# A change to a kernel

A Trainium2 kernel in Tile. Each change is traced through the code before it is run; then its result is given, and at the end why.

## The inputs

From the reference program:

~~~python
D_MODEL = 1024
BATCH = 1
SEQ = 512
DEPTH = 1
LN_EPS = 1e-5
RMS_EPS = 1e-6
GLA_HEADS = 4
GLA_DK = D_MODEL // 2
GLA_DV = D_MODEL
GLA_HK = GLA_DK // GLA_HEADS
GLA_HV = GLA_DV // GLA_HEADS
GLA_GATE_RANK = 16
GLA_TAU = 16.0
GLA_CHUNK = 64
MLA_HEADS = 8
MLA_Q_RANK = 384
MLA_KV_RANK = 256
MLA_NOPE = 128
MLA_ROPE = 64
MLA_V = 128
MLA_QK = MLA_NOPE + MLA_ROPE
ROPE_THETA = 10000.0
Q_BLOCK = 128
D_FF = 4 * D_MODEL
N_BRANCH = 2
DEEPNORM_ALPHA = (2.0 * DEPTH) ** 0.25
DEEPNORM_BETA = (8.0 * DEPTH) ** -0.25
IN_SPLITS = (GLA_DK, GLA_DK, GLA_DV, GLA_DV, GLA_GATE_RANK, MLA_Q_RANK, MLA_KV_RANK + MLA_ROPE, N_BRANCH * D_MODEL)
D_IN = sum(IN_SPLITS)
kernel_name = 'hybrid_gla_mla_deepnorm_block'
~~~

The reference program's inputs, by name, type and shape:

~~~text
x: float32 [1, 512, 1024]
positions: int32 [1, 512]
ln_in_g: float32 [1024]
ln_in_b: float32 [1024]
w_in: float32 [1, 1024, 5840]
w_gla_a2: float32 [1, 16, 512]
b_gla_a2: float32 [1, 512]
gla_norm_g: float32 [1, 1024]
w_o_gla: float32 [1, 1024, 1024]
q_a_norm_g: float32 [1, 384]
w_q_b: float32 [1, 384, 1536]
kv_a_norm_g: float32 [1, 256]
w_kv_b: float32 [1, 256, 2048]
w_o_mla: float32 [1, 1024, 1024]
b_gate: float32 [1, 2048]
w_out: float32 [1, 1024, 1024]
ln1_g: float32 [1, 1024]
ln1_b: float32 [1, 1024]
w_ff1: float32 [1, 1024, 4096]
w_ff2: float32 [1, 4096, 1024]
ln2_g: float32 [1, 1024]
ln2_b: float32 [1, 1024]
~~~

## The kernel

This version passes the check below. Parts that the changes do not touch are left out, as marked.

~~~python
import math
from contextlib import ExitStack
import numpy as np
import concourse.bass as bass
import concourse.tile as tile
from concourse import mybir
from concourse._compat import with_exitstack
F32 = mybir.dt.float32
F32R = mybir.dt.float32r
BF = mybir.dt.bfloat16
I32 = mybir.dt.int32
U8 = mybir.dt.uint8
# ... lines 13 to 15 left out
P = 128
T = 512
D = 1024
NT = T // P
# ... lines 20 to 22 left out
GH = 4
HV = 256
# ... lines 25 to 28 left out
ROPE = 64
HQ = NOPE + ROPE
DFF = 4 * D
ALPHA = 2.0 ** 0.25
C_Q, C_K, C_V, C_R, C_A, C_G = 0, 512, 1024, 2048, 3072, 3792
# ... lines 34 to 36 left out
LKR = 656
# ... lines 38 to 46 left out
def tile_hybrid_block(ctx: ExitStack, tc: tile.TileContext, I, out, dbg=None):
# ... lines 48 to 50 left out
    pa = ctx.enter_context(tc.tile_pool(name="pa", bufs=32))
    pb = ctx.enter_context(tc.tile_pool(name="pb", bufs=22))
# ... lines 53 to 62 left out
    def A(shape, dt=F32, n="a"):
        tag, bufs = ("C", 8) if n in TAG_C else (n, TAG_W[n]) if n in TAG_W else ("A", 24)
        return pa.tile(shape, dt, tag=tag, bufs=bufs, name=nm(n))
    def B(shape, dt=F32, n="b"):
        return pb.tile(shape, dt, tag="B", name=nm(n))
# ... lines 68 to 72 left out
    def MM(n="mm"):
        return pm.tile([P, T], F32, tag="mm", name=nm(n))
# ... lines 75 to 79 left out
    vtt = nc.vector.tensor_tensor
    vts = nc.vector.tensor_scalar
    stt = nc.vector.scalar_tensor_tensor
    gtt = nc.gpsimd.tensor_tensor
    mm = nc.tensor.matmul
    def bcast_row(name):
        t = A([P, D], F32, "bc")
        src = I[name]
        nc.scalar.dma_start(t, bass.AP(tensor=src.tensor, offset=src.offset, ap=[[0, P], [1, D]]))
        return t
    def split(src, hi, lo, scale=None):
        if scale is None:
            act(hi, src, AF.Copy)
            return vtt(lo, src, f(hi), op=ALU.subtract)
        else:
            act(hi, src, AF.Copy, scale=scale)
            return stt(lo, src, scale, f(hi), op0=ALU.mult, op1=ALU.subtract)
# ... lines 97 to 100 left out
        for tt in tts:
# ... lines 102 to 113 left out
    stream = []
# ... lines 115 to 117 left out
    def plan(name, c0, n, k_lo=0, k_hi=None, heads=None, res=False, per=2, parts=1):
        w = I[name]
        K = w.shape[0] // P
        k_hi = K if k_hi is None else k_hi
        idx = []
        for k0 in range(k_lo, k_hi, per):
            nk = min(per, k_hi - k0)
            if heads is None:
                src = w.rearrange("(k p) n -> p k n", p=P)
                dmas = [(slice(0, nk), src[:, k0:k0 + nk, c0:c0 + n], None)]
            else:
                hw, h0, nh = heads
                src = w.rearrange("(k p) (h c) -> p k h c", p=P, c=hw)
                cw, np_ = n // nh // parts, n // parts
                dmas = [((kk, slice(i * np_, (i + 1) * np_)), src[:, k0 + kk, h0:h0 + nh, c0 + i * cw:c0 + (i + 1) * cw], cw)
                        for kk in range(nk) for i in range(parts)]
            idx.append(len(stream))
            stream.append({"dmas": dmas, "nk": nk, "n": n, "res": res})
        return {"idx": idx, "nk": k_hi - k_lo, "per": per}
# ... lines 137 to 150 left out
    def pump(i):
        fetch(i + 1 + DMA_AHEAD)
        while st["spl"] < min(len(stream), i + 2 + SPLIT_AHEAD):
# ... lines 154 to 156 left out
            nk, n = e["nk"], e["n"]
# ... lines 158 to 180 left out
    def spawn(g):
        active.append(g)
        return g
# ... lines 184 to 192 left out
    def finish(*gs):
        while any(g in active for g in gs):
            for g in list(active):
                if g in gs:
                    step(g)
    def part(x, i, c):
        return x[i][:, c] if isinstance(x, tuple) else x[:, i, c]
    def gemm_fm(pl, xs, n, evac, width=None, toks=slice(0, T), accs=None, guard=None):
        na = n // P
        accs = accs or [MM() for _ in range(na)]
        for k in range(pl["nk"]):
            hi, lo = weights(pl, k)
            xh, xl = part(xs[k], 0, toks), part(xs[k], 1, toks)
            first, last = k == 0, k == pl["nk"] - 1
            for a in range(na):
                c = slice(a * P, (a + 1) * P)
                o = accs[a][:, toks]
                mm(o, hi[:, c], xh, start=first, stop=False)
                mm(o, hi[:, c], xl, start=False, stop=False)
                mm(o, lo[:, c], xh, start=False, stop=last)
            if not last:
                tick(width)
        if guard:
            guard()
        if evac is not None:
# ... lines 218 to 223 left out
    def gemm_tm(pls, xs, n, evac, width=None, tts=range(NT), guard=None, ks=None, accs=None, new=None, fine=False):
        accs = {} if accs is None else accs
        ticks = [0]
        share = n <= 256 and len(pls) == 1 and len(tts) == NT
        nk = pls[0]["nk"]
        for k in ks or range(nk):
            ws = [weights(pl, k) for pl in pls]
            first, last = k == 0, k == nk - 1
            for tt in tts:
                c = slice(tt * P, (tt + 1) * P)
                xh, xl = xs[k][:, 0, c], xs[k][:, 1, c]
                for j, (hi, lo) in enumerate(ws):
                    if first:
                        if share and tt % 2:
                            accs[tt, j] = accs[tt - 1, j][:, 256:]
                        else:
                            accs[tt, j] = (new or MM)()
                    o = accs[tt, j][:, :n]
                    opens = first and not (share and tt % 2)
                    mm(o, xh, hi[:, :n], start=opens, stop=False, skip_group_check=share)
                    mm(o, xh, lo[:, :n], start=False, stop=False, skip_group_check=share)
                    mm(o, xl, hi[:, :n], start=False, stop=last, skip_group_check=share)
                ticks[0] += 1
                if fine is True or fine and ticks[0] % fine == 0:
                    tick(width)
            if not last and not fine:
                tick(width)
        if evac is None:
            return accs
        if guard:
            guard()
        todo = [(tt, j) for tt in tts for j in range(len(pls))]
        for i, (tt, j) in enumerate(todo):
            evac(tt, j, accs[tt, j])
            if i == len(todo) // 2 - 1:
                pump(pls[-1]["idx"][-1] + 1)
        tick(width)
    HOMES = "wwrawarawawawa"
    half = LAT // 2
    PL = {}
    for i in range(2):
        PL["lat", i] = plan("w_in", C_A + i * half, half, res=True)
# ... lines 266 to 289 stand in the diff
    FMO = (("11", 0), ("21", 1), ("t1", 2), ("22", 5), ("t2", 3), ("t3", 6), ("t4", 4))
    HELD = (("21", "f1"), ("21", "g0"), ("22", "g0"))
    ORDER = {"g0": ("11", "t1", "t2", "22", "t3", "21", "t4")}
    UNITS = {"g0": ("w_in", C_G, 2), "g1": ("w_in", C_G + D, 2), "f1": ("w_ff1", 3 * D, 2)}
    def plan_src(key, seq, homes):
        PL[key] = []
        for n, op in enumerate(seq):
            PL[key].append(len(stream))
            stream.append({"src": lambda q=(key, op): WQ[q], "nk": 2, "n": T, "res": False, "ahead": 2,
                           "home": homes[n % len(homes)]})
    def u_src(key, i, j, g):
        name, c0, gs = UNITS[key]
        src = I[name].rearrange("(k p) n -> p k n", p=P)
        c0 += (j * gs + g) * 256
        return src[:, i:8:2, c0:c0 + 256]
    def u_sum(key, a, to, g, x, new=None):
        src = WQ[key, (a, g)]
        t = WQ[key, (to, g)] = src if new is None else new
        with tc.issue_after(st["lo"].ins):
            vtt(t, src, x, op=ALU.add)
    def plan_unit(*seq):
        for key, op in seq:
            for g in range(UNITS[key][2]):
                PL[key, op, g] = len(stream)
                e = {"nk": 4, "n": 256, "res": False}
                if op[0] != "t" and (op, key) not in HELD:
                    e["dmas"] = [(slice(0, 4), u_src(key, int(op[0]) - 1, int(op[1]) - 1, g), None)]
                else:
                    e["src"] = lambda q=(key, (op, g)): WQ[q]
                    if key == "g0" and op in ("t1", "t2"):
                        e["ahead"], e["home"] = 2, "wr"[g]
                if op == ("t1" if key == "g0" else "22"):
                    e["post"] = lambda raw, q=(key, "t1", "t2", g): u_sum(*q, WQ[q[0], ("22", q[3])] if q[0] == "g0" else raw)
                    if key == "f1":
                        e["post2"] = lambda raw, q=(key, "12", "t3", g): u_sum(*q, raw)
                elif op == "t2":
                    e["post2" if key == "f1" else "post"] = lambda raw, q=(key, "t2", "t4", g): u_sum(*q, WQ[q[0], ("21", q[3])])
                stream.append(e)
    GATES = [("g0", op) for op in ORDER["g0"][:-1]] + [("g1", "11"), ("g0", "t4")] + [("g1", op) for op, _ in FMO[1:]]
    plan_unit(*GATES)
    plan_qr(0)
    PL["yg", 0] = plan("w_o_gla", 0, T)
    def plan_pair(pr):
        PL["qn", pr] = plan("w_q_b", 0, 2 * P, heads=(HQ, 2 * pr, 2))
        PL["kn", pr] = plan("w_kv_b", 0, 2 * P, heads=(2 * P, 2 * pr, 2))
        PL["mv", pr] = plan("w_kv_b", P, 2 * P, heads=(2 * P, 2 * pr, 2))
    plan_pair(0)
    plan_qr(1)
    PL["yg", 1] = plan("w_o_gla", T, T)
# ... lines 339 to 341 left out
    for mb in range(2):
        PL["ym", mb] = plan("w_o_mla", mb * T, T)
    for key in (("yg", 1), ("ym", 0), ("ym", 1)):
        for i in PL[key]["idx"]:
            stream[i]["fine"] = True
    def plan_zip(key, specs):
        pls = [{"idx": [], "nk": 8, "per": 2} for _ in specs]
        for k0 in range(0, 8, 2):
            for j, (name, c0, kb, res) in enumerate(specs):
                pls[j]["idx"] += plan(name, c0, T, kb + k0, kb + k0 + 2, res=res)["idx"]
        PL[key] = pls
    plan_zip("out", [("w_out", 0, 0, True), ("w_out", T, 0, True)])
    FC = 4
    F1 = [((0, 4), (4, 2), (6, 2))] + [tuple((b, 2) for b in range(0, 8, 2))] * 2 + [()]
# ... lines 356 to 358 left out
    for ci in range(FC):
        nb = 8
        for b, w in F1[ci]:
            PL["f1", ci, b] = plan("w_ff1", (fb + b) * P, w * P, res=(ci == 0 and b == 0), per=8 // w)
        if ci < FC - 1:
            plan_src(("f2", ci), [(op, hf) for op, hf, _ in WIN], HOMES)
# ... lines 365 to 368 left out
    def ln_rows(src, dst, mv, on_act=False, behind=None):
# ... lines 370 to 385 left out
    def ln_transpose(rows, g, b, outs, hf, alt=False, n="h0"):
# ... lines 387 to 407 left out
    hT = []
    def ln_in0():
        behind = None
        for tt in range(2):
            behind = ln_rows(xt[tt], xt[tt], mvin[:, tt, :], on_act=tt == 0, behind=behind)
        yield from ln_transpose(xt, g_in, b_in, hT, 0, alt=True)
# ... lines 414 to 418 left out
    for dst, c0, n in ((cb[:, :n0], 0, n0), (masks[:, T - P:], n0, P), (cb[:, n0:], n0 + P, 32)):
# ... lines 420 to 443 left out
        for tt in range(NT):
# ... lines 445 to 466 left out
        vtt(tmp, src, cs, op=ALU.mult)
# ... lines 468 to 472 left out
        def e(a, j, ps):
            if lat[a] is None:
                lat[a] = A([P, LAT], F32, "lat")
            if (a + i) % 2 == 0:
                nc.vector.tensor_copy(lat[a][:, i * half:(i + 1) * half], ps[:, :half])
            else:
                act(lat[a][:, i * half:(i + 1) * half], ps[:, :half], AF.Copy)
# ... lines 480 to 489 left out
    def rms_T(c0, n, g, outs, rest):
        ss = S([P, NT], F32, "ss")
        for tt in range(NT):
# ... lines 493 to 496 left out
        rs = S([P, NT], F32, "rs")
        gtt(rs, ss, mhalf[:, :NT], op=ALU.pow)
        yield
        for tt in range(NT):
            vts(lat[tt][:, c0:c0 + n], lat[tt][:, c0:c0 + n], rs[:, tt:tt + 1], None, op0=ALU.mult)
        yield
        for k in range(n // P):
            p = PX()
            for tt in range(NT):
                nc.tensor.transpose(p[:, tt * P:(tt + 1) * P], lat[tt][:, c0 + k * P:c0 + (k + 1) * P], ident)
            yield
            o = A([P, 2, T], F32R, "latT")
            split(p, o[:, 0, :], o[:, 1, :], scale=g[:, k:k + 1])
            outs.append(o)
            rest.append(DR([P, 2, T], "latd"))
            nc.sync.dma_start(rest[-1], f(o))
    t_ln = [None]
    def latents():
        p = PX()
        for tt in range(NT):
            nc.tensor.transpose(p[:16, tt * P:(tt + 1) * P], lat[tt][:, 0:16], ident)
        act(wa, wa2, AF.Copy)
        vtt(wa[64:80], wa2[64:80], f(wa[64:80]), op=ALU.subtract)
        act(aT, wa2, AF.Copy, scale=0.0)
        yield
        for i in (0, 2):
            act(aT[32 * i:32 * i + 16], p[:16, :], AF.Copy)
        at = B([16, T], F32, "at")
# ... lines 525 to 528 left out
        for h in range(GH):
            z = PX()
            mm(z, wa[:, h * P:(h + 1) * P], aT, start=True, stop=True)
# ... lines 532 to 534 left out
            vts(g, z, bga[:, h:h + 1], 0.0, op0=ALU.add, op1=ALU.min)
            azs.append(az)
            GL.append(g)
            if h % 2 == 1:
                yield
        with tc.issue_after(last.ins):
            for h in range(GH):
                last = act(azs[h], azs[h], AF.Exp, scale=-1.0)
        yield
        with tc.issue_after(last.ins):
            for h in range(GH):
                last = act(azs[h], azs[h], AF.Ln, bias=1.0)
        t_ln[0] = last
        for h in range(GH):
            gtt(GL[h], GL[h], azs[h], op=ALU.subtract)
        yield
    def latents2():
# ... lines 552 to 556 left out
        for tt in range(NT):
            src = lat[tt][:, LKR:LKR + ROPE]
            vtt(kt1[:, tt], src, cs2[:, tt], op=ALU.mult)
            vtt(kt2[:, tt, 0:32], src[:, 32:64], sn2[:, tt, 0:32], op=ALU.mult)
            vtt(kt2[:, tt, 32:64], src[:, 0:32], sn2[:, tt, 32:64], op=ALU.mult)
        vtt(kr, kt1, kt2, op=ALU.add)
        yield
        yield from rms_T(LKV, KVR, kvg, ckT, ckd)
        ckT.clear()
        KK = A([P, 2, T], F32R, "KK")
        nc.gpsimd.memset(f(KK[ROPE:, 1, :]), 0.0)
        p = PX()
        for tt in range(NT):
            nc.tensor.transpose(p[:ROPE, tt * P:(tt + 1) * P], kr[:, tt], ident)
        yield
        for i in range(2):
            act(KK[i * ROPE:(i + 1) * ROPE, 0, :], p[:ROPE], AF.Copy)
        vtt(KK[:ROPE, 1, :], p[:ROPE], f(KK[:ROPE, 0, :]), op=ALU.subtract)
        KKs.append(KK)
    def lr(t2, s):
        v = t2[:, 0, :]
# ... lines 578 to 619 stand in the diff
            for p in range(4):
                t = B([P, 2, 256], F32R, "xr")
# ... lines 622 to 638 stand in the diff
            if n + 1 < len(RW) and RW[n + 1][1] not in nat:
                x_load(RW[n + 1][1])
            if ph in nat:
                i, h = nat[ph]
                x = [tuple(hT[2 * p + i][:, w, 256 * h:256 * h + 256] for w in range(2)) for p in range(4)]
            else:
# ... lines 645 to 660 stand in the diff
                    if (hf, pp) in RT:
                        tick(None)
            if ph in (0, 3, 2):
                for t in range(2):
# ... lines 665 to 679 stand in the diff
    def gla_levels(h):
        qk = QK[h]
        QK[h] = None
        rp = A([P, 2, T], F32, "rp")
        act(rp[:, 1, :], GL[h], AF.Copy)
        nc.gpsimd.memset(rp[:, 0, :], 0.0)
        SD = B([P, NT, P], F32, "SD")
        SDf = SD.rearrange("p t i -> p (t i)")
        s128 = s256 = None
        def advance(s):
            Rv, Pv = pairs(rp[:, 0, :], s), pairs(rp[:, 1, :], s)
            n = T // (2 * s)
            gtt(Rv[:, :, 0, :], Rv[:, :, 0, :], Pv[:, :, 1, s - 1:s].to_broadcast([P, n, s]), op=ALU.add)
            gtt(Pv[:, :, 1, :], Pv[:, :, 1, :], Pv[:, :, 0, s - 1:s].to_broadcast([P, n, s]), op=ALU.add)
        def vec(s):
            E = B([P, T], F32, "E")
            for w in range(2):
                act(pairs(E, s)[:, :, w, :], pairs(rp[:, w, :], s)[:, :, w, :], AF.Exp, scale=1.0 / 16.0)
            M = B([P, T], F32, "M")
            vtt(pairs(M, s), pairs(E, s), lr(qk, s), op=ALU.mult)
# ... lines 700 to 702 left out
        def take(s, p):
            nonlocal s128, s256
            if s <= 64:
                n, m = 64 // s, rows(s)
                mk = lmask[:m, LEVELS.index(s), :].rearrange("p (n s) -> p n s", s=s)
# ... lines 708 to 711 left out
            elif s == 128:
                s128 = B([P, 2, 2, P], F32R, "s128")
                split(p[:, :256].rearrange("p (a b) -> p a b", b=P), s128[:, 0], s128[:, 1])
            else:
                s256 = A([P, 2, 2, 2 * P], F32R, "s256")
                split(p.rearrange("p (a b) -> p a b", b=256), s256[:, 0], s256[:, 1])
        q1 = B([P, NT, 64], F32, "q1")
        act(q1, pairs(rp[:, 1, :], 1)[:, :, 1, :], AF.Exp, scale=1.0 / 16.0)
        xs = [B([P, 2, 192], F32, "x1") for _ in range(2)]
        for i in range(2):
            t2 = slice(2 * i * P, 2 * (i + 1) * P)
            act(xs[i][:, :, :P], qk[:, 1, t2].rearrange("p (t i) -> p t i", i=P), AF.Copy)
            vtt(xs[i][:, :, P:], q1[:, 2 * i:2 * i + 2, :],
                qk[:, 1, t2].rearrange("p (t n two) -> p t n two", t=2, two=2)[:, :, :, 1], op=ALU.mult)
# ... lines 726 to 728 left out
        for i in range(2):
            p = PX()
            for t in range(2):
                c = slice((2 * i + t) * P, (2 * i + t + 1) * P)
                mm(p[:, t * 192:(t + 1) * 192], qk[:, 0, c], xs[i][:, t, :], start=True, stop=True)
            px1.append(p)
# ... lines 735 to 737 left out
        for i, p in enumerate(px1):
            pt = p[:, :384].rearrange("p (t c) -> p t c", c=192)
            d = SD[:, 2 * i:2 * i + 2, :]
            vtt(d, pt[:, :, :P], ident[:, None, :].to_broadcast([P, 2, P]), op=ALU.mult)
# ... lines 742 to 744 left out
        while s < T:
            p = PX()
            if s <= 64:
                for tt in range(NT):
                    c = slice(tt * P, (tt + 1) * P)
                    mm(p[:rows(s), tt * 64:(tt + 1) * 64].rearrange("p (n s) -> p n s", s=s),
                       M[:, tt * P:tt * P + rows(s)], pairs(M[:, c], s)[:, :, 1, :], start=True, stop=True)
            elif s == 128:
                for i in range(2):
                    mm(p[:, i * P:(i + 1) * P], M[:, 2 * i * P:(2 * i + 1) * P],
                       M[:, (2 * i + 1) * P:(2 * i + 2) * P], start=True, stop=True)
            else:
                for j in range(2):
                    mm(p[:, j * 256:(j + 1) * 256], M[:, j * P:(j + 1) * P], M[:, 256:], start=True, stop=True)
            if prev is not None:
                take(*prev)
            prev = (s, p)
            s *= 2
            if s < T:
                M = vec(s)
            yield
        sd = A([P, 2, NT, P], F32R, "sd")
        act(sd[:, 0], SD, AF.Copy)
        gtt(sd[:, 1], SD, f(sd[:, 0]), op=ALU.subtract)
        take(*prev)
# ... lines 770 to 776 stand in the diff
            if i == j:
                return sd[:, w, i, :]
# ... lines 779 to 785 stand in the diff
            if i % 2 == 0:
# ... lines 787 to 795 stand in the diff
                yield
        vts(ss, ss, 4.0 / HV, 4.0 * RMS_EPS, op0=ALU.mult, op1=ALU.add)
        rs = S([P, NT], F32, "grs")
        gtt(rs, ss, mhalf[:, :NT], op=ALU.pow)
        yield
# ... lines 801 to 807 stand in the diff
            p = PX()
            for tt in range(NT):
                nc.tensor.transpose(p[:, tt * P:(tt + 1) * P], og[tt // 2][:, tt % 2, kk * P:(kk + 1) * P], ident)
            yield
            o = A([P, 2, T], F32R, "ogT")
            split(p, o[:, 0, :], o[:, 1, :], scale=glg[:, k:k + 1])
            ogT[k] = o
    omT = [None] * MH
    STAG = 3
    QS = [None] * MH
    scale = HQ ** -0.5
    tabs = []
    def tables():
        tab = A([P, 2, T], F32, "tab")
        for i, (src, c0) in enumerate(((cs2, 0), (sn2, 32))):
            p, w = PX(), B([P, NT, 4, 32], F32, "tabw")
            act(w, src[:, :, None, c0:c0 + 32].to_broadcast([P, NT, 4, 32]), AF.Copy)
            for tt in range(NT):
                nc.tensor.transpose(p[:, tt * P:(tt + 1) * P], w[:, tt].rearrange("p a b -> p (a b)"), ident)
            act(tab[:, i], p, AF.Copy)
        tabs.append(tab)
    def mla_qr(g):
# ... lines 830 to 832 left out
        ps = []
        def ev_qr(a, p):
            ps.append(p)
# ... lines 836 to 839 left out
            for i, (x, y, op) in enumerate(((ps[0], ps[1], ALU.subtract), (ps[1], ps[0], ALU.add))):
                t1 = B([P, T], F32, "rt1")
                t2 = B([P, T], F32, "rt2")
                with tc.issue_after(st["lo"].ins):
                    vtt(t1, x, cos, op=ALU.mult)
                    vtt(t2, y, sin, op=ALU.mult)
                    vtt(t1, t1, t2, op=op)
                q2 = [B([P, T], F32R, "q2") for _ in range(2)]
                split(t1, *q2, scale=scale)
                parts.append(q2)
# ... lines 850 to 857 left out
    def mla_pair(pr):
# ... lines 859 to 861 left out
        def ev_v(a, j, ps):
            t = B([P, 2, 256], F32R, "mv")
            split(ps[:, :256], t[:, 0, :], t[:, 1, :])
            vt[a] = t
        def ev_n(dst, sc):
            def e(a, ps):
                dst[a] = A([P, 2, T], F32R, "qn")
                split(ps, dst[a][:, 0, :], dst[a][:, 1, :], scale=sc)
            return e
        gemm_fm(PL["qn", pr], qlT, 256, ev_n(qn, scale))
        gemm_fm(PL["kn", pr], ckT, 256, ev_n(kn, None))
        return ([spawn(mla_head(2 * pr + a, a, qn[a], kn[a], vt)) for a in range(2)],
                lambda guard=None: gemm_tm([PL["mv", pr]], ckT, 256, ev_v, guard=guard))
    def mla_head(h, hl, qn, kn, vt):
        for _ in range((0 if h == MH - 1 else STAG) * hl):
# ... lines 877 to 880 left out
        for i in range(NT):
# ... lines 882 to 893 left out
            else:
                mm(o, qn[:, 0, c], kn[:, 0, :n], start=True, stop=False)
                mm(o, qn[:, 0, c], kn[:, 1, :n], start=False, stop=False)
                mm(o, qn[:, 1, c], kn[:, 0, :n], start=False, stop=False)
                mm(o, qs[:, c], KK[:, 0, :n], start=False, stop=False)
                mm(o, qs[:, c], KK[:, 1, :n], start=False, stop=True)
            Pm = P02[:, :P] if i == 0 else P02[:, P:] if i == 2 else B([P, T], F32, "Pm")
            mx = S([P, 1], F32, "mx")
            nc.vector.tensor_tensor_reduce(Pm[:, :n], o, masks[:, T - n:], scale=-1.0, scalar=3e38,
                                           op0=ALU.add, op1=ALU.min, accum_out=mx)
            sme = S([P, 1], F32, "sme")
            act(Pm[:, :n], Pm[:, :n], AF.Exp, scale=-1.0, bias=mx, accum_out=sme)
            nc.vector.reciprocal(sme, sme)
            vts(Pm[:, :n], Pm[:, :n], sme, None, op0=ALU.mult)
            Ps.append(Pm)
            if i != 0:
                yield
        PT = [A([P, 2, T], F32R, "PT0"), A([P, 2, T], F32R, "PT1"), B([P, 2, 256], F32R, "PT2")]
        plan_t = ([(i, 0, i) for i in range(4)], [(i - 1, 1, i) for i in range(1, 4)] + [(3, 3, 3)],
                  [(i - 2, 2, i) for i in range(2, 4)])
        for b, (pl, pt) in enumerate(zip(plan_t, PT)):
# ... lines 915 to 918 left out
            split(p[:, :n], pt[:, 0, :], pt[:, 1, :])
# ... lines 920 to 922 left out
        while vt[NT - 1] is None:
            yield
        o = PX()
        for j in range(NT):
            c = slice(hl * P, (hl + 1) * P)
            vh, vl = vt[j][:, 0, c], vt[j][:, 1, c]
            if j == 0:
                ph, pl, od = PT0[:, 0, :], PT0[:, 1, :], o
            elif j == 1:
                ph, pl, od = PT1[:, 0, :384], PT1[:, 1, :384], o[:, 128:]
            elif j == 2:
# ... lines 934 to 936 left out
            mm(od, vh, ph, start=j == 0, stop=False)
            mm(od, vh, pl, start=False, stop=False)
            mm(od, vl, ph, start=False, stop=j == NT - 1)
        yield
        om = A([P, 2, T], F32R, "omT")
        st["om"] = split(o, om[:, 0, :], om[:, 1, :])
        omT[h] = om
    def ln_in1():
# ... lines 945 to 954 left out
        yield from ln_transpose(xt, g_in, b_in, hT, 1, alt=False)
    hsd = []
    def h_early():
        for _ in range(0):
            yield
        Xs = []
        for p in range(4):
            raw = [B([P, T], F32, "hraw") for _ in range(2)]
            for i in range(2):
                h = hT[2 * p + i]
                vtt(raw[i], f(h[:, 0]), f(h[:, 1]), op=ALU.add)
            a11, a12, a21, a22 = raw[0][:, :256], raw[1][:, :256], raw[0][:, 256:], raw[1][:, 256:]
            X = [B([P, 2, 256], F32, "hx") for _ in range(2)]
            vtt(X[0][:, 0], a21, a22, op=ALU.subtract)
            vtt(X[0][:, 1], X[0][:, 0], a11, op=ALU.subtract)
            vtt(X[1][:, 0], a12, X[0][:, 1], op=ALU.add)
# ... lines 971 to 978 stand in the diff
                xs = [B([P, 2, 256], F32R, "hs") for _ in range(2)]
                split(x, *xs)
                for w in range(2):
                    nc.sync.dma_start(d[:, :, w], f(xs[w]))
                yield
    t_ln1 = spawn(ln_in1())
    t_prep = None
    for hf in range(2):
# ... lines 987 to 1000 stand in the diff
    finish(t_prep, t_lat)
    lv = [False] * GH
    def lane_levels():
        for h in range(GH):
            yield from gla_levels(h)
            lv[h] = True
    def lane_out():
        for h in range(GH):
            yield from gla_out(h)
    t_lv, t_out = spawn(lane_levels()), spawn(lane_out())
    def levels_upto(h):
# ... lines 1012 to 1021 stand in the diff
            for i in range(2):
                h = srcs[2 * p + i]
                vtt(raw[:, i], f(part(h, 0, slice(0, T))), f(part(h, 1, slice(0, T))), op=ALU.add)
            yield
            a11, a12, a21, a22 = raw[:, 0, :256], raw[:, 1, :256], raw[:, 0, 256:], raw[:, 1, 256:]
            X = A([P, 4, 256], F32, "hx")
            vtt(X[:, 0], a21, a22, op=ALU.subtract)
            vtt(X[:, 1], X[:, 0], a11, op=ALU.subtract)
            vtt(X[:, 2], a12, X[:, 1], op=ALU.add)
            vtt(X[:, 3], a11, a21, op=ALU.subtract)
            yield
            o = {0: (0, 0), 1: (1, 0), 4: (1, 1)}
            o = {ph: tuple(part(srcs[2 * p + i], w, slice(256 * h, 256 * h + 256)) for w in range(2))
                 for ph, (i, h) in o.items()}
            xs = new()
            for i in range(2):
                xh, xl = xs[i]
                split(X[:, 2 * i:2 * i + 2], xh, xl)
                o[(2, 5)[i]], o[(3, 6)[i]] = (xh[:, 0], xl[:, 0]), (xh[:, 1], xl[:, 1])
            yield
            ops.append(o)
    def u_load(key, op, dma=nc.sync.dma_start):
        for g in range(UNITS[key][2]):
            t = WQ[key, (op, g)] = A([P, 4, 256], F32, "wq")
            dma(t, u_src(key, *{"21": (1, 0), "22": (1, 1)}.get(op, (0, 1)), g))
            if op[0] == "t":
                nc.gpsimd.dma_start(t, u_src(key, *{"t1": (0, 0), "t3": (1, 1)}[op], g), accum_op=ALU.add)
    def unit(key, ops, evac, after=None, pb=None):
        bank, e1, e5, u2 = {}, {}, {}, {}
        def prod(op):
            ph = dict(FMO)[op]
            opens = ph in (0, 2, 1)
            for g in range(UNITS[key][2]):
                bk = ("a" if ph in (0, 3, 6, 4) else "b" if ph in (2, 5) else "c", g)
                if ph == 1 and key == "g0":
                    bank[bk] = bank["b", g]
                elif opens:
                    bank[bk] = (PX if ph == 1 else (pb or MM) if ph == 2 else MM)()
                o, it = bank[bk], PL[key, op, g]
                pump(it)
                hi, lo = stream[it]["w"]
                for k in range(4):
                    while len(ops) <= k or ph not in ops[k]:
                        tick(3)
                    xh, xl = ops[k][ph]
                    for a in range(2):
                        c = slice(a * P, (a + 1) * P)
                        oa = o[:, a * 256:(a + 1) * 256]
                        mm(oa, hi[:, k, c], xh, start=opens and k == 0 and a == 0, stop=False, skip_group_check=True)
                        mm(oa, hi[:, k, c], xl, start=False, stop=False, skip_group_check=True)
                        mm(oa, lo[:, k, c], xh, start=False, stop=k == 3, skip_group_check=True)
                    if k%2:
                        tick(3)
                if ph == 0:
                    e1[g] = B([P, T], F32, "e1")
                    act(e1[g], o, AF.Copy)
                elif ph == 1:
                    vtt(e1[g], o, e1[g], op=ALU.add)
                    evac(0, 0, g, e1[g], True)
                elif ph == 2:
                    e5[g] = B([P, T], F32, "e5")
                    act(e5[g], o, AF.Copy)
                elif ph == 3:
                    u2[g] = B([P, T], F32, "u2")
                    act(u2[g], o, AF.Copy)
                if ph == (5 if key == "g0" else 3):
                    vtt(u2[g], bank["b", g], u2[g], op=ALU.subtract)
# ... lines 1089 to 1092 left out
                elif ph == 4:
                    evac(0, 1, g, o, False)
            if after:
                after(op)
        return prod
    def gemm_unit(key, ops, evac, after=None):
        prod = unit(key, ops, evac, after)
        for op, _ in FMO:
            prod(op)
    gt = [None] * NK
    def gate(br, m, ps, tk):
        if gt[m] is None:
            gt[m] = A([P, 2, T], F32, "gt")
        act(gt[m][:, br, tk], ps, AF.Tanh, scale=0.5, bias=hbg[:, br * NK + m:br * NK + m + 1])
    def ev_gate(j, i, g, ps, _):
        for a in range(2):
            gate(1, 4 * j + 2 * g + a, ps[:, a * 256:(a + 1) * 256], slice(256 * i, 256 * i + 256))
    def ev_gate0(j, i, g, ps, _):
        for a in range(2):
            gate(0, 4 * j + 2 * g + a, ps[:, a * 256:(a + 1) * 256], slice(256 * i, 256 * i + 256))
    hops = []
    def h_load():
        for p in range(4):
            o = {0: (0, 0), 1: (1, 0), 4: (1, 1)}
            hops.append({ph: tuple(part(hT[2 * p + i], w, slice(256 * h, 256 * h + 256)) for w in range(2))
                         for ph, (i, h) in o.items()})
        for x, ph in enumerate((2, 3, 5, 6)):
            for p in range(4):
                t = B([P, 2, 256], F32R, "sh")
# ... lines 1122 to 1134 stand in the diff
            u_load("g0", "21")
        if op == "t1":
            u_load("g1", "t1")
    def after(op):
        if op == "11":
            u_load("g1", "t3")
            u_load("g1", "21")
        if op in ("t2", "t4"):
            for outs, rest in {"t2": ((qlT, qld),), "t4": ((ckT, ckd),)}[op]:
                for d in rest:
                    outs.append(A([P, 2, T], F32R, "latT"))
                    nc.sync.dma_start(f(outs[-1]), d)
    prods = {"g0": unit("g0", hops, ev_gate0, after0), "g1": unit("g1", hops, ev_gate, after)}
    for key, op in GATES:
        prods[key](op)
        if op == "t4" and key == "g0":
            finish(*t_gla)
    hT = hops = None
    def y_gla(mb):
        def ev_y(a, ps):
            g = gt[mb * 4 + a]
            stt(g[:, 0, :], g[:, 0, :], 1.0, ps, op0=ALU.add, op1=ALU.mult)
        gemm_fm(PL["yg", mb], ogT, T, ev_y)
    mT = []
    def y_mla(mb, guard=None):
        def ev_y2(a, ps):
            g = gt[mb * 4 + a]
            stt(g[:, 1, :], g[:, 1, :], 1.0, ps, op0=ALU.add, op1=ALU.mult)
            vtt(g[:, 0, :], g[:, 0, :], g[:, 1, :], op=ALU.add)
            m = A([P, 2, T], F32R, "mT")
            st["om"] = split(g[:, 0, :], m[:, 0, :], m[:, 1, :], scale=0.5)
            mT.append(m)
        gemm_fm(PL["ym", mb], omT_lazy, T, ev_y2, guard=guard)
    class Lazy:
        def __getitem__(self, h):
            while omT[h] is None:
# ... lines 1171 to 1181 left out
    t1, mv = mla_pair(1)
    mv(lambda: finish(*t0))
    t2, mv = mla_pair(2)
    mv(lambda: finish(*t1))
    t3, mv = mla_pair(3)
    mv(lambda: finish(*t2))
    y_mla(0)
    res = []
    def residual():
        for tt in range(NT):
            t = A([P, D], F32, "res")
            nc.sync.dma_start(t, I["x"][tt * P:(tt + 1) * P, :])
            res.append(t)
# ... lines 1195 to 1197 left out
        act(bg, bg, AF.Copy, scale=ALPHA)
        act(bb, bb, AF.Copy, scale=ALPHA)
        yield
        while len(mT) < NK:
            yield
        for tt in range(NT):
            t = res[tt]
            with tc.issue_after(st["om"].ins):
                stt(t, t, mvin[:, tt, 0:1], bg, op0=ALU.subtract, op1=ALU.mult)
                stt(t, t, mvin[:, tt, 1:2], bb, op0=ALU.mult, op1=ALU.add)
            yield
    def ev_res(a, j, ps):
        vtt(res[a][:, j * T:(j + 1) * T], ps, res[a][:, j * T:(j + 1) * T], op=ALU.add)
    acc01 = {}
    t_res = spawn(residual())
    def out_early():
        gemm_tm(PL["out"], mT, T, None, tts=(0, 1), ks=range(4), accs=acc01, new=PX)
    y_mla(1, out_early)
    h1T = []
    def ln1(hf):
        for tt in (2 * hf, 2 * hf + 1):
            mv = S([P, 2], F32, "mv")
            ln_rows(res[tt], res[tt], mv)
        yield
        for k, _ in enumerate(ln_transpose(res, ln1g, ln1b, h1T, hf, n="h1")):
            if k % 2:
                yield
    gemm_tm(PL["out"], mT, T, ev_res, tts=(0, 1), ks=range(4, NK), accs=acc01)
# ... lines 1226 to 1241 left out
        for tt in range(NT):
# ... lines 1243 to 1246 left out
    def ln2(tt, bst=None, end=None):
# ... lines 1248 to 1257 left out
        for src, c in ((r[:, :w], slice(0, w)), (r[:, w:] if end is None else end, slice(w, D))):
# ... lines 1259 to 1272 left out
    def win_sums(ci):
# ... lines 1274 to 1278 left out
        for hf in range(2):
            q12 = WQ.pop((("f2", ci), ("12", hf)))
            t1 = WQ[("f2", ci), ("T1", hf)] = A([P, 2, T], F32, "T1")
# ... lines 1282 to 1286 left out
            t2 = WQ[("f2", ci), ("T2", hf)] = A([P, 2, T], F32, "T2")
# ... lines 1288 to 1306 left out
    def win_f2(ci, hid):
        bank = {}
        for n, (op, hf, ph) in enumerate(WIN):
# ... lines 1310 to 1326 left out
            if n in (5, 6):
                t2, q21 = WT.pop((ci, n - 5))
# ... lines 1329 to 1352 left out
    class Halves:
        def __init__(self, ts, j, g, a):
            self.ts, self.j, self.g, self.a = ts, j, g, a
        def __getitem__(self, ix):
            _, w, c = ix
# ... lines 1358 to 1361 left out
    hops, t_h1 = [], []
# ... lines 1363 to 1367 left out
    WT = {}
# ... lines 1369 to 1459 left out
def _host(inputs):
    arrays = {n: np.ascontiguousarray(np.asarray(inputs[n]).reshape(s)) for n, s in _FLAT.items()}
    def cols(name):
# ... lines 1463 to 1492 left out
~~~

## The check

Each version is built for the chip and then run in the instruction-level simulator with its race detector on. The run must end, and the outputs must be finite and agree with the reference within bounds. A version can fail by a data race, a semaphore race, a deadlock, NaN or inf, wrong values, a read of memory that it has not written, or a refusal by the build. The simulator fills memory that was never written with NaN and refuses most reads of bytes that still belong to an earlier tile. Tile gives a tile its slot at its first write; tiles of one tag take their slots in the order in which the code first writes them, while other ready work may be reordered; a deadlock over slots is found when the kernel is built.

## Change 1, to the kernel above

~~~diff
--- before.py
+++ after.py
@@ -266,24 +266,25 @@
     PL["q"] = plan("w_in", C_Q, T)
     PL["k"] = plan("w_in", C_K, T)
     WQ = {}
-    RY, RT, RA4 = (4, 4, 2, 2, 1, 2, 2), ((0, 0), (1, 0), (1, 1)), "t1"
+    RT, RA4 = ((0, 0), (1, 0), (1, 1)), "t1"
+    RY = {"r": (1, 1, 1, 1, 1, 1, 1), "v": (4, 4, 2, 2, 1, 2, 2)}
     RW = (("11", 0), ("21", 1), ("t2", 3), ("t1", 2), ("t3", 6), ("22", 5), ("t4", 4))
-    def r_src(op, hf):
+    COL = {"r": C_R, "v": C_V}
+    def tm_src(key, op, hf):
         i, j = int(op[0]) - 1, int(op[1]) - 1
-        c0 = C_R + j * T
+        c0 = COL[key] + j * T
         return I["w_in"].rearrange("(k p) n -> p k n", p=P)[:, 4 * hf + i:4 * hf + i + 3:2, c0:c0 + T]
-    PL["v", 0] = plan("w_in", C_V, T)
-    PL["r"] = []
-    for op, _ in RW:
-        for hf in range(2):
-            PL["r"].append(len(stream))
-            e = {"nk": 2, "n": T, "res": False, "ahead": 2, "home": "wwwwrwrwrwwwrw"[2 * RW.index((op, _)) + hf]}
-            if op[0] == "t":
-                e["src"] = lambda q=("r", op, hf): WQ[q]
-            else:
-                e["dmas"] = [(slice(0, 2), r_src(op, hf), None)]
-            stream.append(e)
-    PL["v", 1] = plan("w_in", C_V + T, T)
+    for key in ("r", "v"):
+        PL[key] = []
+        for n, (op, _) in enumerate(RW):
+            for hf in range(2):
+                PL[key].append(len(stream))
+                e = {"nk": 2, "n": T, "res": False, "ahead": 2, "home": "wwwwrwrwrwwwrw"[2 * n + hf]}
+                if op[0] == "t":
+                    e["src"] = lambda q=(key, op, hf): WQ[q]
+                else:
+                    e["dmas"] = [(slice(0, 2), tm_src(key, op, hf), None)]
+                stream.append(e)
     def plan_qr(g):
         PL["qr", g] = plan("w_q_b", NOPE, 4 * ROPE, heads=(HQ, 4 * g, 4), parts=2)
     HOME = {"w": ("whi", "wlo"), "r": ("wraw", "wraw"), "a": ("xh", "xl")}
@@ -578,42 +579,36 @@
         return bass.AP(tensor=v.tensor, offset=v.offset, ap=[v.ap[0], [2 * s, T // (2 * s)], [T + s, 2], [1, s]])
     def pairs(v, s):
         return v.rearrange("p (n two s) -> p n two s", two=2, s=s)
-    Vh = [None] * GH
-    Rg = [None] * GH
+    Vt = {(j, i): None for j in range(2) for i in range(2)}
+    Rg = {(j, i): None for j in range(2) for i in range(2)}
+    vn, rgn = [0, 0], [0, 0]
     ogT = [None] * NK
-    def proj_v(hp, guard=None):
-        hs = (2 * hp, 2 * hp + 1)
-        def e(a, j, ps):
-            for i, h in enumerate(hs):
-                if Vh[h] is None:
-                    Vh[h] = (A([P, NT, HV], F32R, "vh"), A([P, NT, HV], F32R, "vl"))
-                split(ps[:, i * HV:(i + 1) * HV], Vh[h][0][:, a, :], Vh[h][1][:, a, :])
-        gemm_tm([PL["v", hp]], hT, T, e, guard=guard, fine=3)
-    def silu(j, a, ps):
-        th = B([P, T], F32, "th")
-        act(th, ps, AF.Tanh, scale=0.5)
-        for i in range(2):
-            h = 2 * j + i
-            if Rg[h] is None:
-                Rg[h] = A([P, NT, HV], F32, "rg")
-            stt(Rg[h][:, a, :], th[:, i * HV:(i + 1) * HV], 1.0, ps[:, i * HV:(i + 1) * HV],
-                op0=ALU.add, op1=ALU.mult)
-            rgn[h] += 1
-    rgn = [0] * GH
-    def r_acc(to, op):
+    def tm_acc(key, to, op):
         for hf in range(2):
-            nc.gpsimd.dma_start(WQ["r", to, hf], r_src(op, hf), accum_op=ALU.add)
-    def r_load(to):
+            nc.gpsimd.dma_start(WQ[key, to, hf], tm_src(key, op, hf), accum_op=ALU.add)
+    def tm_load(key, to):
         for hf in range(2):
-            t = WQ["r", to, hf] = A([P, 2, T], F32, "wq")
-            nc.sync.dma_start(t, r_src("12", hf))
-    def r_prep():
-        for (fn, *args), wait in zip(((r_load, "t2"), (r_acc, "t2", "11"), (r_load, "t1"), (r_acc, "t2", "22"), (r_load, "t3"),
-                                      (r_acc, "t1", "11"), (r_acc, "t3", "22")), RY):
-            fn(*args)
+            t = WQ[key, to, hf] = A([P, 2, T], F32, "wq")
+            nc.sync.dma_start(t, tm_src(key, "12", hf))
+    def tm_prep(key):
+        for (fn, *args), wait in zip(((tm_load, "t2"), (tm_acc, "t2", "11"), (tm_load, "t1"), (tm_acc, "t2", "22"),
+                                      (tm_load, "t3"), (tm_acc, "t1", "11"), (tm_acc, "t3", "22")), RY[key]):
+            fn(key, *args)
             for _ in range(wait):
                 yield
-    def proj_r():
+    def silu(j, a, src):
+        th = B([P, T], F32, "th")
+        act(th, src, AF.Tanh, scale=0.5)
+        if Rg[j, a // 2] is None:
+            Rg[j, a // 2] = A([P, 2, T], F32, "rg")
+        stt(Rg[j, a // 2][:, a % 2, :], th, 1.0, src, op0=ALU.add, op1=ALU.mult)
+        rgn[j] += 1
+    def v_tile(j, a):
+        if Vt[j, a // 2] is None:
+            Vt[j, a // 2] = A([P, 2, T], F32, "vr")
+        vn[j] += 1
+        return Vt[j, a // 2][:, a % 2, :]
+    def proj_tm(key, after=None):
         bank, e, xs = {}, {}, {}
         def x_load(ph):
             xs[ph] = []
@@ -622,17 +617,22 @@
                 x = (2, 3, 5, 6).index(ph)
                 nc.sync.dma_start(f(t), hsd[p][x // 2][:, x % 2])
                 xs[ph].append((t[:, 0], t[:, 1]))
-        def r_out(ph, bank, e):
+        def out(ph, bank, e):
             for t in range(2):
                 a, b = bank["a", t], bank["b", t]
-                if ph == 4:
+                if ph == 4 and key == "r":
                     silu(0, 2 + t, a)
+                elif ph == 4:
+                    act(v_tile(0, 2 + t), a, AF.Copy)
                 else:
                     o, x, y, op, j, tt = {1: (0, b, e.get((0, t)), ALU.add, 0, t), 6: (2, e.get((2, t)), a, ALU.subtract, 1, 2 + t),
                                           5: (3, b, e.get((3, t)), ALU.subtract, 1, t)}[ph]
-                    vtt(e[o, t], x, y, op=op)
-                    yield
-                    silu(j, tt, e[o, t])
+                    if key == "v":
+                        vtt(v_tile(j, tt), x, y, op=op)
+                    else:
+                        vtt(e[o, t], x, y, op=op)
+                        yield
+                        silu(j, tt, e[o, t])
                 yield
         nat = {0: (0, 0), 1: (1, 0), 4: (1, 1)}
         for n, (op, ph) in enumerate(RW):
@@ -645,16 +645,16 @@
                 x = xs.pop(ph)
             opens = ph in (0, 1, 2)
             for hf in range(2):
-                it = PL["r"][2 * n + hf]
+                it = PL[key][2 * n + hf]
                 pump(it)
                 hi, lo = stream[it]["w"]
                 for pp in range(2):
                     xh, xl = x[2 * hf + pp]
                     for t in range(2):
-                        key = ("a" if ph in (0, 3, 6, 4) else "b", t)
+                        bk = ("a" if ph in (0, 3, 6, 4) else "b", t)
                         if ph in (0, 1) and not hf and not pp:
-                            bank[key] = MM()
-                        o, c = bank[key], slice(t * P, (t + 1) * P)
+                            bank[bk] = MM()
+                        o, c = bank[bk], slice(t * P, (t + 1) * P)
                         mm(o, xh[:, c], hi[:, pp], start=opens and not hf and not pp, stop=False, skip_group_check=True)
                         mm(o, xh[:, c], lo[:, pp], start=False, stop=False, skip_group_check=True)
                         mm(o, xl[:, c], hi[:, pp], start=False, stop=hf == 1 and pp == 1, skip_group_check=True)
@@ -665,15 +665,15 @@
                     e[ph, t] = B([P, T], F32, "er")
                     act(e[ph, t], bank["b" if ph == 2 else "a", t], AF.Copy)
             else:
-                spawn(r_out(ph, bank, e))
+                spawn(out(ph, bank, e))
                 if ph in (4,):
                     finish(active[-1])
             if op == RA4:
-                r_acc4()
-    def r_acc4():
-        for hf in range(2):
-            WQ["r", "t4", hf] = WQ["r", "t2", hf]
-        r_acc("t4", "21")
+                for hf in range(2):
+                    WQ[key, "t4", hf] = WQ[key, "t2", hf]
+                tm_acc(key, "t4", "21")
+            if after:
+                after(op)
     SS = [None] * GH
     def rows(s):
         return P - s if s >= 32 else P
@@ -770,7 +770,7 @@
         SS[h] = (sd, s128, s256)
         yield
     def gla_out(h):
-        while SS[h] is None or Vh[h] is None or rgn[h] < NT:
+        while SS[h] is None or vn[h // 2] < NT or rgn[h // 2] < NT:
             yield
         sd, s128, s256 = SS[h]
         def blk(j, i, w):
@@ -779,7 +779,11 @@
             if j // 2 == i // 2:
                 return s128[:, w, j // 2, :]
             return s256[:, w, j, (i - 2) * P:(i - 1) * P]
-        vh, vl = Vh[h]
+        cols = slice(h % 2 * HV, (h % 2 + 1) * HV)
+        vs = A([P, NT, HV], F32R, "vh"), A([P, NT, HV], F32R, "vl")
+        for i in range(2):
+            split(Vt[h // 2, i][:, :, cols], *[t[:, 2 * i:2 * i + 2, :] for t in vs])
+        vh, vl = [[t[:, jj, :] for jj in range(NT)] for t in vs]
         ss = S([P, NT], F32, "gss")
         ps = []
         for i in range(NT):
@@ -787,9 +791,9 @@
                 ps.append(PX())
             o = ps[i // 2][:, (i % 2) * HV:(i % 2 + 1) * HV]
             for j in range(i + 1):
-                mm(o, blk(j, i, 0), vh[:, j, :], start=j == 0, stop=False)
-                mm(o, blk(j, i, 0), vl[:, j, :], start=False, stop=False)
-                mm(o, blk(j, i, 1), vh[:, j, :], start=False, stop=j == i)
+                mm(o, blk(j, i, 0), vh[j], start=j == 0, stop=False)
+                mm(o, blk(j, i, 0), vl[j], start=False, stop=False)
+                mm(o, blk(j, i, 1), vh[j], start=False, stop=j == i)
             sq = B([P, HV], F32, "osq")
             act(sq, o, AF.Square, accum_out=ss[:, i:i + 1])
             if i >= 1:
@@ -801,7 +805,7 @@
         og = [B([P, 2, HV], F32, "og") for _ in range(2)]
         for i in range(NT):
             o = ps[i // 2][:, (i % 2) * HV:(i % 2 + 1) * HV]
-            stt(og[i // 2][:, i % 2, :], o, rs[:, i:i + 1], Rg[h][:, i, :], op0=ALU.mult, op1=ALU.mult)
+            stt(og[i // 2][:, i % 2, :], o, rs[:, i:i + 1], Rg[h // 2, i // 2][:, i % 2, cols], op0=ALU.mult, op1=ALU.mult)
         yield
         for kk in range(2):
             k = 2 * h + kk
@@ -971,8 +975,6 @@
             vtt(X[1][:, 1], a11, a21, op=ALU.subtract)
             Xs.append(X)
             yield
-        for _ in range(5):
-            yield
         for p, X in enumerate(Xs):
             hsd.append([DR([P, 2, 2, 256], "hsd") for _ in range(2)])
             for d, x in zip(hsd[p], X):
@@ -987,14 +989,14 @@
         if hf == 1:
             finish(t_ln1)
             t_prep = spawn(prep())
-            t_rp = spawn(r_prep())
+            t_rp = spawn(tm_prep("r"))
         def lat_guard():
             finish(t_ln1)
             st["gates"] = st["h0"]
         for i in range(2):
             gemm_tm([PL["lat", i]], hT, half, ev_lat(i), tts=(2 * hf, 2 * hf + 1), guard=lat_guard if i and not hf else None)
+    t_he = spawn(h_early())
     t_lat = spawn(latents())
-    t_he = spawn(h_early())
     gemm_fm(PL["q"], hT, T, ev_q)
     t_lat2 = spawn(latents2())
     gemm_fm(PL["k"], hT, T, ev_k)
@@ -1012,10 +1014,10 @@
         while not lv[h]:
             step(t_lv)
     WID[0] = 4
-    proj_v(0)
     finish(t_he, t_rp)
-    proj_r()
-    finish(t_lat2)
+    t_vp = spawn(tm_prep("v"))
+    proj_tm("r")
+    finish(t_lat2, t_vp)
     def op_sums(srcs, new, ops):
         for p in range(4):
             raw = A([P, 2, T], F32, "hraw")
@@ -1122,13 +1124,13 @@
                 nc.sync.dma_start(f(t), hsd[p][x // 2][:, x % 2])
                 hops[p][ph] = (t[:, 0], t[:, 1])
             yield
-    u_load("g0", "t1")
-    u_load("g0", "22")
-    u_load("g0", "t3")
     def g_start():
         levels_upto(1)
         spawn(h_load())
-    proj_v(1, g_start)
+    proj_tm("v", lambda op: op == "22" and u_load("g0", "t1"))
+    u_load("g0", "22")
+    u_load("g0", "t3")
+    g_start()
     t_gla = [t_lv, t_out]
     def after0(op):
         if op == "11":
~~~

### Trace

1. The diff, hunk by hunk.
 - Stream: two V plans around seven R products become 14 entries for "r", then 14 for "v". `RY` is keyed by projection and `COL` picks the column base.
 - `Vh` (8 tiles of [P, NT, HV]) becomes `Vt` (4 tiles of [P, 2, T], name "vr"). `Rg` is regrouped by (column half, token pair). `vn` and `rgn` are indexed by column half.
 - `proj_v` goes; `proj_tm(key, after)` generalises `proj_r`, with `key` in the bank dictionary renamed `bk`.
 - `gla_out` waits on `vn` and `rgn`, splits V itself into a "vh" and a "vl" tile, and reads `Rg` by `cols`.
 - `h_early` loses five yields and is spawned before `latents`. `tm_prep("v")` runs beside `proj_tm("r")`. The `u_load` calls for g0 move, t1 into a callback and 22 and t3 after the V projection.

2. Source addresses. `tm_src("v","11",0)`: i=0, j=0, c0=1024, k blocks 0:3:2 = {0, 2}, columns 1024..1535. `"22",1`: i=1, j=1, c0=1536, blocks 5:8:2 = {5, 7}, columns up to 2047. C_R is 2048, so V stays inside its own 1024 columns. The shape [P, 2, T] matches `slice(0, 2)` of the entry. Nothing is out of bounds.

3. Does the V algebra put each quarter in its place? `out` gives ph 1 → (j 0, tile t), ph 6 → (j 1, tile 2+t), ph 5 → (j 1, tile t), ph 4 → (j 0, tile 2+t). For R these go to `silu(j, tt, ...)` with the same numbers, and V calls `v_tile(j, tt)`. The four phases with t = 0, 1 cover all eight (j, a) pairs once, so `vn[j]` ends at 4 = NT. The weight sums for "v" use the same ops as "r", so the identity carries over, as both are linear products of the same `hT`.

4. `gla_out` indexing. Head 3: h//2 = 1, `cols = slice(256, 512)`. `Vt[1, i][:, :, cols]` is [P, 2, 256], and `t[:, 2*i:2*i+2, :]` is [P, 2, 256]. For i = 1 it fills tokens blocks 2 and 3. `vh[j]` is `t[:, jj, :]`, [P, 256]. The stationary `blk(j, i, w)` is unchanged. Gating: `Rg[1, i // 2][:, i % 2, cols]` is [P, 256] against `o` of [P, 256]. Before these reads, `vn[1] >= NT` and `rgn[1] >= NT`. `vn` rises inside `v_tile`, just before the write is emitted, but the caller emits that write before any yield, so no generator can see the count without the write.

5. Operand legality. `vtt(v_tile(j, tt), x, y, op=op)` has one PSUM input (`a` or `b`) and one SBUF input (`e`). PSUM page, in the Trainium skill: a VectorE instruction may take at most one tensor input from PSUM, so this is legal. `act(v_tile(0, 2 + t), a, AF.Copy)` is ScalarE from PSUM to SBUF in fp32. The accumulating DMA stays on `nc.gpsimd`; the DMA page of the Trainium skill ties accumulate to that engine. Two accumulates on one tile (t2 += 11, t2 += 22) are accesses to a Tile tile and are tracked.

6. Can V's t2 be split before its sums are emitted? The prep is finished by `finish(t_lat2, t_vp)` only after `proj_tm("r")`. Number r as 0..13 and v from 14; v's t2 is 18. `pump(13)` splits below 13+2+SPLIT_AHEAD. `SPLIT_AHEAD` is not printed. In the passing code, R's t4 (index 12) is named only after op t1, whose last pump is 7; so 12 was not reached from 7, a distance of 5. From 13 to 18 is also 5, with the same "ahead": 2. It closes under the same lookahead.

7. The same for R's t2 after the K plan: the last K entry is five before it, and K no longer has V behind it. `RY["r"]` is all ones, seven steps, spawned before the second half of the latent product, with the q and k products still to tick. The sums should be emitted well before; `finish(t_he, t_rp)` then confirms the end.

8. g0's t1: its post reads `WQ["g0", ("22", g)]`, but `u_load("g0", "22")` now follows the whole V projection. Is t1 split inside it? With v's last entry at 27, g0 "11" is 28 and 29, t1 is 30. From pump 27, t1 is three ahead, and it carries `e["ahead"], e["home"] = 2, ...`. If 2 is a cap on lookahead, it is split only from pump 28, after the loads. The lines that use "ahead" (154 to 180) are left out, so this is not proved. The t1 load itself follows op 22, whose last pump is 25, five before 30.

9. Bank reuse in `proj_tm`. Bank "b" is read by `out(1)` and reopened by ph 2 (op t1) with start; bank "a" is read by `out(6)` and then accumulated into by ph 4. Between each pair lies one op, three ticks. R's `out` needs steps 1 and 3 for its two PSUM reads. Question: does the added `t_vp` starve it? Candidates are `t_lat2`, `t_lv`, `t_out`, `t_vp` and `out`, with `WID[0] = 4`. With `t_lat2` done, four tasks fit four steps per tick and `out` gets three. If `t_lat2` still lives at ticks 7 to 9, five compete. `t_lat2` was spawned before the k product and should be near its end by then, after those ticks and six of R. The body of `tick` is left out, so a margin of zero remains a risk. For V, `out` reads one tile per step, needs two steps, and `t_vp` is finished.

10. Slots. V held 8 tiles of 4 KiB; now 4 hold raw V, plus a "vh" and a "vl" tile per head inside `gla_out`. "wq" tiles rise by six beside R's six, but R's t1 and t3 are consumed as V's later loads arrive. In tag B with 22 slots, `proj_tm` holds about 4 `er`, 8 `xr` and a `th` or two; a head of `gla_levels` adds about 6, and each finished head holds one `s128`. `gla_out` of head 0 now waits for V's last op rather than R's, so about three heads' `s128` stay. Ticks over R and V number 42, near the old total of 43 with both `proj_v` runs, so about three heads are held and the sum sits near 21 or 22, with the `xr` readers free to run ahead. `TAG_W` and `TAG_C` are left out; no cycle is visible.

11. `hsd`: `finish(t_he, ...)` precedes `proj_tm("r")`, so `hsd[p]` exists for `x_load`. `hT` stays alive until after the gates. The removed yields carried no waits.

12. Weighing. No printed line fails with certainty. The leading risks are step 9 (wrong values through late PSUM reads), step 10 (slot deadlock) and step 8 (a missing name at build). The riskiest new access is the read of `Vt` in `gla_out`, closed by `while SS[h] is None or vn[h // 2] < NT or rgn[h // 2] < NT`. The forecast is a pass, with moderate confidence.

Verdict before the run: it passes the check (chance of passing: 66 in 100).

### Result

The version deadlocked.

~~~text
DeadlockException: Deadlock detected!
Tile wraw_654_3086 (needed by I-3087, InstDMACopy from kernel.py::149) is waiting for a slot of tag 'wraw' of pool 'pa' (bufs=3); all of that tag's slots are held by wraw_612_2837, wraw_626_2908, wraw_651_3054.
Tile whi_602_2753 (needed by I-2755, InstActivation from kernel.py::164) is waiting for a slot of tag 'whi' of pool 'pa' (bufs=2); all of that tag's slots are held by whi_582_2629, whi_595_2694.
Tile osq_566_2503 (needed by I-2504, InstActivation from kernel.py::798) is waiting for a slot of tag 'B' of pool 'pb' (bufs=22); all of that tag's slots are held by e1_537_2371, e1_548_2420, e5_557_2469, s128_368_1678, s128_445_1983, s128_513_2267, sh_520_2291, sh_521_2293, sh_522_2295, sh_523_2297, sh_528_2329, sh_529_2331, sh_530_2333, sh_531_2335, sh_533_2363, sh_534_2365, sh_535_2367, sh_536_2369, sh_542_2394, sh_543_2396, sh_544_2398, sh_545_2400.
If the tiles on a line above must be live at the same time, raise bufs= for their tag or give some of them another tag.
  line 1491, in kernel: with _tile.TileContext(nc, schedule_with_timeline_sim=True) as tc:
~~~

## Trying a fix

The `osq` line names tag `B`, 22 slots: two `e1`, one `e5`, three `s128`, sixteen `sh`. Counting generator steps from `g_start`, `h_load` emits its sixteen `sh` in four ticks. `osq_566`, emitted after `e5_557`, is likely head 1's first, with `s128` of heads 1 to 3 held. The oldest `sh` need the second column group of t1, whose last products follow that head's blocked PSUM reads in the code. The `whi` and `wraw` lines are likely backlog. The change set this off: the replacement of `proj_v(0)` and `proj_v(1, g_start)` by `proj_tm("v")` withholds the first half of V until op t4, so `gla_out` overlaps no V product. A repair can retire the first heads before `sh` fills the tag. `g_start` is the place: both heads' levels and inputs are ready there, and no buffer count changes.

~~~diff
--- before.py
+++ after.py
@@ -1127,4 +1127,6 @@
     def g_start():
         levels_upto(1)
+        while ogT[3] is None:
+            step(t_out)
         spawn(h_load())
     proj_tm("v", lambda op: op == "22" and u_load("g0", "t1"))
~~~

Heads 0 and 1 finish before any `sh` exists. Head 2 then runs beside `h_load`; when head 3 asks for its first `osq`, the count is 16 + 2 + 1 + 1 = 20, so slots remain. The tightest moment is the second `e1` beside two `og`, at most 22. The loop ends because `vn[0]`, `rgn[0]` and both levels are complete. Risks are a tag `A` cycle hidden so far and the unprinted `step`; a pass is somewhat likelier than not. Chance of passing: 69 in 100.

The patched version passed the check.

The pass, in the simulator and not on a chip, confirms that retiring two heads before `spawn(h_load())` cures the fault; which heads held `s128` is a guess resting on the left-out `tick`. "The oldest `sh` need the second column group of t1" misses their later reader in g1. The patch gives up the overlap of two heads with the gates; one head was not tried. The forecast's counts of 20 and 22 leave out `e5` and `u2`: the printed code makes two of each for g0, which with two `e1` could take all six remaining slots, so those counts did not show that the tag had room. Loading fewer phases at a time in `h_load` is another place; as long as one `hops` serves both units, all sixteen `sh` are still needed by g0's t3 and kept for g1.

## Why change 1 failed

Tiles of a tag get their slots in code order, and a slot returns only after the last use of its tile. That rule comes from the stated Tile behaviour.

One `hops` serves both `unit("g0", hops, ...)` and `unit("g1", hops, ...)`, so no `sh` is free before g1's use of its phase. Finishing g0's t1 therefore releases nothing. Yet `finish(*t_gla)` follows g0's t4, before every g1 product except `11`. Whatever `gla_out` still has to emit then must share six slots with `e1`, `e5` and `u2`, and the `e1` tiles stay until op `21`.

In the passing kernel the same loads began at the end of `proj_v(1)`. Heads 0 and 1 needed only the earlier `proj_v(0)` and R, so their `gla_out` could run before that phase.

The patched version restores that head start: their `s128`, `osq` and `og` are emitted before the first `sh`, and only two heads share the six slots.

On a chip. The build stops while the instructions are being ordered, so no program exists and nothing reaches a chip.

The trace in hindsight. Step 10 went wrong. It added `er`, `xr`, `th` and `s128` inside `proj_tm`, reached "near 21 or 22" and concluded "no cycle is visible". It had noticed that "`gla_out` of head 0 now waits for V's last op", but did not carry that delay into the gate phase that follows.

The printed code showed enough to raise the alarm. `vn[0]` is completed by phase 4, the last entry of `RW`, and `lane_out` takes the heads in order, so no `gla_out` can start its products before V's last op. Directly afterwards come `g_start()` and its 16 `B(..., "sh")`, shared by both units, against `bufs=22`.

Step 8 left open a missing name and step 9 late PSUM reads. The patched version keeps the t1 load, the 22 load and `out` unchanged and passes, so neither fault was met. Ranking these beside the slot risk hid the one for which a count was at hand.

To carry over. When a change delays the consumer of tiles held in a shared tag, recount that tag in the phase where the consumer now runs, including tiles that phase preloads and keeps for a later user. Here 16 preloaded tiles of 22 could not be freed until after the delayed work had to finish.
